# Two-layer decoder with short-convolution and mLSTM mixers and gated feed-forward

A Trainium2 kernel in raw Bass, and a series of changes to it. Each change is traced through the code, then its result is given.

Weights arrive by DMA in blocks through the four slots of `raw`; the Scalar and Vector engines split each block into `w_hi` and `w_lo`, and the Tensor engine multiplies these with split activations in `x_hi`/`x_lo` or `z_hi`/`z_lo`. Results land in eight PSUM banks, four for each half of the sequence, and the Vector engine empties them into `y`, `us`, `conv_in`, `big` or `v_sb`. The feed-forward has six parts, of which the four middle ones run in a `Fori` loop of `LOOPED` trips on every engine. Order between engines comes from counting semaphores: a `Counts` object per compute engine turns increments into wait targets, and inside the loop the target grows by a fixed number per trip. At the end output rows pass through three slots of `big`, each with its own `out_done` semaphore.

## The inputs

The reference program's inputs, by name, type and shape:

~~~text
x: float32 [1, 1024, 1024]
p: float32 [2, 1, 1024, 256]
norm_mix_pre: float32 [2, 1024]
norm_mix_post: float32 [2, 1024]
norm_ffn_pre: float32 [2, 1024]
norm_ffn_post: float32 [2, 1024]
sc_w_in: float32 [1, 1024, 3072]
sc_w_conv: float32 [1, 3, 1024]
sc_w_out: float32 [1, 1024, 1024]
ml_w_in: float32 [1, 1024, 3080]
ml_gate_bias: float32 [1, 8]
ml_head_norm: float32 [1, 1024]
ml_w_out: float32 [1, 1024, 1024]
ffn_w_up: float32 [2, 1024, 5632]
ffn_w_conv: float32 [2, 3, 2816]
ffn_w_down: float32 [2, 2816, 1024]
ple_norm_gate: float32 [2, 1024]
ple_w_gate: float32 [2, 1024, 1024]
ple_w_proj: float32 [2, 256, 1024]
ple_norm_out: float32 [2, 1024]
~~~

## The kernel

This version passes the check below. Parts that the changes do not touch are left out, as marked.

~~~python
import concourse.bass as bass
from concourse import mybir
from contextlib import ExitStack
FP32 = mybir.dt.float32
FP32R = mybir.dt.float32r
ALU = mybir.AluOpType
ACT = mybir.ActivationFunctionType
P = 128
D = 1024
SEQ = 1024
DEPTH = 2
PD = 256
MLSTM_GATES = 3072
HEADS = 4
QKH = 128
VH = 256
FF = 2816
EPS = 1e-6
HALF = SEQ // 2
BLOCKW = 512
DT = D // P
SLOTS = 8
RAWS = 4
CH = SEQ // P
ONES = 1024.0
FIRST_TILES = 2
PARTS = 1 + (FF // P - FIRST_TILES) // 4
LOOPED = PARTS - 2
PER_PART = {"w_hi": 24, "w_lo": 24, "block_used": 14, "acc": 32, "bank_free": 32, "halo": 8, "tap": 24, "gelu": 8,
            "act_prod": 8, "z_hi": 8, "z_ready": 8}
class Plan:
    def __init__(self):
        self.groups = []
        self.block0 = []
        self.at = {}
        self.used0 = []
        self.z0 = []
        self.blocks = self.used = self.z = 0
    def add(self, key, k):
        self.at[key] = len(self.groups)
        self.groups.append(k)
        self.block0.append(self.blocks)
        self.used0.append(self.used)
        self.z0.append(self.z)
        self.blocks += k
        self.used += k - 1 if k == SLOTS else 0
        self.z += 2 * {"b": 4, "o": 4, "up": 2}.get(key[1], 0)
def make_plan():
    plan = Plan()
    for layer in range(DEPTH):
        for part in range(2):
            for kind in ("c", "u", "b") if layer == 0 else ("qk", "v", "o"):
                plan.add((layer, kind, part), DT)
            for g in range(2):
                plan.add((layer, "mix", part, g), 4)
        plan.add((layer, "up", 0, 0), DT)
        for g in range(2):
            plan.add((layer, "down", 0, g), FIRST_TILES)
        for part in range(1, PARTS):
            for g in range(2):
                plan.add((layer, "up", part, g), DT)
            for g in range(2):
                plan.add((layer, "down", part, g), 4)
        for g in range(2):
            plan.add((layer, "proj", g), PD // P)
        for g in range(2):
            plan.add((layer, "gate", g), DT)
    return plan
class Counts:
    def __init__(self, sems):
        self.sems = sems
        self.n = {}
        self.per = None
        self.i = None
    def value(self, name, back=0):
        n = self.n.get(name, 0) - back
        if self.per is None or not self.per.get(name, 0):
            return max(n, 0)
        return self.i * self.per[name] + n
    def up(self, name):
        self.n[name] = self.n.get(name, 0) + 1
        return self.sems[name], 1
    def next(self, name, k=1):
        self.n[name] = self.n.get(name, 0) + k
        return self.sems[name], self.value(name)
    def now(self, name, back=0):
        return self.sems[name], self.value(name, back)
    def skip(self, name, k=1):
        self.n[name] = self.n.get(name, 0) + k
    def enter(self, i):
        self.per, self.i = PER_PART, i
    def leave(self, trips):
        self.n = {k: v + (trips - 1) * self.per.get(k, 0) for k, v in self.n.items()}
        self.per = self.i = None
GATE_ABS, GATE_ROWS_DONE, GATE_COLUMNS_DONE, GATE_EXPS = 13, 22, 28, 5
SEMS = ("pow_in w_hi w_lo block_used acc bank_free sq_tmp sq_sum norm_col norm_c1 norm_c2 norm_diag norm_row rs "
        "x_old x_t x_new x_hi x_ready halo tap cu gelu act_prod z_hi z_ready p_t p_hi p_lo sig gated "
        "const const_t const_c xin_t xin_ss xin_hi xin_ready "
        "gate_w gate_acc gate_ev gate_step gate_e gate_t "
        "core_a core_d core_e core_sw core_num core_u core_r core_den c_upd0 c_upd core_hn core_ss core_rstd "
        "core_h2 core_ht core_h out_t out_c").split()
def decoder_kernel(nc, x, p, norm_mix_pre, norm_mix_post, norm_ffn_pre, norm_ffn_post, sc_w_in, sc_w_conv,
                   sc_w_out, ml_w_in, ml_gate_bias, ml_head_norm, ml_w_out, ffn_w_up, ffn_w_conv, ffn_w_down,
                   ple_norm_gate, ple_w_gate, ple_w_proj, ple_norm_out, out):
    plan = make_plan()
    ctx = ExitStack()
    with ctx:
        def sb(name, shape, dt=FP32):
            return ctx.enter_context(nc.sbuf_tensor(name, shape, dt))
        S = {name: ctx.enter_context(nc.semaphore(name)) for name in SEMS}
        raw_in = [ctx.enter_context(nc.semaphore(f"raw_in{i}")) for i in range(RAWS)]
        x_in = [ctx.enter_context(nc.semaphore(f"x_in{i}")) for i in range(CH)]
        const_in = ctx.enter_context(nc.semaphore("const_in"))
        gate_w_in = ctx.enter_context(nc.semaphore("gate_w_in"))
        p_in = ctx.enter_context(nc.semaphore("p_in"))
        out_done = [ctx.enter_context(nc.semaphore(f"out_done{i}")) for i in range(3)]
        raw = sb("raw", [P, RAWS, BLOCKW])
        w_hi = sb("w_hi", [P, SLOTS, BLOCKW], FP32R)
        w_lo = sb("w_lo", [P, SLOTS, BLOCKW], FP32R)
        x_hi = sb("x_hi", [P, DT, SEQ], FP32R)
        x_lo = sb("x_lo", [P, DT, SEQ], FP32R)
        z_hi = sb("z_hi", [P, 4, SEQ], FP32R)
        z_lo = sb("z_lo", [P, 4, SEQ], FP32R)
        y = sb("y", [P, DT, SEQ])
        rs = sb("rs", [P, SEQ])
        ident = sb("ident", [P, P])
        ones = sb("ones", [P, P])
        gains = sb("gains", [P, 260])
        small = sb("small", [P, 304])
        mask = sb("mask", [P, P])
        big = sb("big", [P, 4, SEQ])
        area = sb("area", [P, 8 * 2 * (VH + 1)])
        us = sb("us", [P, 2, HALF])
        core = sb("core", [P, 2562])
        psum = ctx.enter_context(nc.psum_tensor("psum", [P, 8, BLOCKW], FP32))
        rs_post = area[:, 0:512]
        sq = area[:, 512:1536].rearrange("p (h n) -> p h n", h=2)
        x_old = area[:, 1536:2560].rearrange("p (b n) -> p b n", b=2)
        xn = area[:, 2560:3584].rearrange("p (b n) -> p b n", b=2)
        sqt = area[:, 3584:4096]
        v_sb = area[:, :].rearrange("p (c j e) -> p c j e", c=CH, j=2)
        diag = core[:, 0:512]
        conv_in = core[:, 512:1540].rearrange("p (b n) -> p b n", b=2)
        halo_keep = core[:, 1540:1548].rearrange("p (t n) -> p t n", t=4)
        v_tmp = big[:, 0, :].rearrange("p (b n) -> p b n", b=2)
        p_rows = big[:, 1:3, :].rearrange("p a n -> p (a n)").rearrange("p (c f) -> p c f", c=CH)
        conv_out = big
        out_rows = big[:, 1:4, :]
        sqt_core = us[:, 0, 0:VH]
        rows = core[:, 0:1024]
        state = core[:, 1024:1538].rearrange("p (j e) -> p j e", j=2)
        dmat = core[:, 1538:1666]
        sw = core[:, 1666:1794]
        qw = core[:, 1794:1922]
        kw = core[:, 1922:2050]
        hn = core[:, 2050:2306]
        hn2 = core[:, 2306:2562]
        rows2 = y[:, 6, :]
        pow_in = small[:, 288:296]
        minus_half = small[:, 296:304]
        gate_raw = small[:, 160:224].rearrange("p (k c) -> p k c", k=DT)
        gate_g = small[:, 224:288].rearrange("p (k c) -> p k c", k=DT)
        zf_hi = z_hi[:, :, :].rearrange("p a n -> p (a n)")[:, 0:DT * 68].rearrange("p (k c) -> p k c", k=DT)
        zf_lo = z_lo[:, :, :].rearrange("p a n -> p (a n)")[:, 0:DT * 68].rearrange("p (k c) -> p k c", k=DT)
        c1 = small[:, 0:4]
        c2 = small[:, 4:8]
        c2_pre = small[:, 8:16]
        ss_in = small[:, 16:24]
        dec = small[:, 24:25]
        den = small[:, 25:26]
        ss_raw = small[:, 144:152]
        rden = small[:, 26:27]
        hss = small[:, 27:28]
        hrstd = small[:, 28:29]
        bias_i = small[:, 29:30]
        bias_f = small[:, 30:31]
        head_gain = small[:, 32:40]
        m_state = small[:, 40:48]
# ... lines 179 to 181 left out
        NORMS = [norm_mix_pre, norm_mix_post, norm_ffn_pre, norm_ffn_post, ple_norm_gate, ple_norm_out]
        SC_COL, HN_COL, FF_COL = 96, 120, 128
        def norm_col(which, layer, t=0):
            return (which * DEPTH + layer) * DT + t
        def sc_col(tap, t):
            return SC_COL + tap * DT + t
        def ff_col(layer, tap, t):
            return FF_COL + (layer * 3 + tap) * (FF // P) + t
        def half(h):
            return slice(h * HALF, (h + 1) * HALF)
# ... lines 192 to 219 left out
        def gain_of(key, k):
            which = {"c": 0, "u": 0, "b": 0, "qk": 0, "v": 0, "o": 0, "up": 2, "gate": 4}.get(key[1])
            return None if which is None else norm_col(which, key[0], k)
        def body_keys(layer, part):
            return [(layer, "up", part, 0), (layer, "up", part, 1), (layer, "down", part, 0), (layer, "down", part, 1)]
# ... lines 225 to 283 left out
        def feed_part(e, layer, part):
            keys = body_keys(layer, part)
            for n, key in enumerate(keys):
                if part == PARTS - 1 and n == 3:
                    break
                e.empty(key, 0)
                e.splits(keys[n + 1] if n < 3 else (layer, "up", part + 1, 0))
                e.empty(key, 1)
        def boundary(e, layer, done, key0, key1, post):
            blocks = [(key0, k) for k in range(plan.groups[plan.at[key0]])]
            e.empty(done, 0)
            for b in blocks[:4]:
                e.split(*b)
            e.norm(rs_post, c2)
            if key0[1] == "proj":
                e.p_split(0)
            e.renew(layer, post, 0, blocks[4:])
            e.empty(done, 1)
            e.norm(rs[:, half(0)], c2_pre[:, 0:4])
            e.norm(rs_post, c2)
            if key0[1] == "proj":
                e.p_split(1)
            e.renew(layer, post, 1, [(key1, k) for k in range(plan.groups[plan.at[key1]])])
            e.empty(key0, 0)
            e.norm(rs[:, half(1)], c2_pre[:, 4:8])
        def last_branch(key):
            return key[1] == "gate" or (key[1] == "mix" and key[2] == 1) or (key[1] == "down" and key[2] == PARTS - 1)
        def is_loop(key):
            return key[1] in ("up", "down") and 1 <= key[2] < PARTS - 1
        class Common:
            def __init__(self, engine, compute):
                self.eng, self.nc = engine, compute
                self.c = Counts(S)
                self.i = 0
            def splits(self, key):
                for k in range(plan.groups[plan.at[key]]):
                    self.split(key, k)
            def loop(self, trips, body):
                with self.eng.Fori(0, trips) as i:
                    self.i = i
                    self.c.enter(i)
                    body()
                self.i = 0
                self.c.leave(trips)
            def split(self, key, k):
                pass
            def norm(self, dst, factors):
                pass
            def p_split(self, h):
                pass
            def gates(self):
                pass
            def store(self, h):
                pass
        with nc.Block() as block:
            @block.sync
            def _(sp):
                def load(key, k, i=0):
                    b = plan.block0[plan.at[key]] + k
                    if b >= RAWS:
                        sp.wait_ge(S["w_lo"], i * PER_PART["w_lo"] + b - RAWS + 1)
                    src = block_source(key, k, i)
                    dst = raw[:, b % RAWS, :]
                    if len(src.shape) == 3:
                        dst = dst.rearrange("p (s c) -> p s c", s=2)
                    sp.dma_start(dst, src).then_inc(raw_in[b % RAWS], 16)
                def group(key, i=0):
                    for k in range(plan.groups[plan.at[key]]):
                        load(key, k, i)
                for tb in range(CH):
                    sp.dma_start(y[:, tb, :], x[0, tb * P:(tb + 1) * P, :]).then_inc(x_in[tb], 16)
# ... lines 355 to 376 left out
                for layer in range(DEPTH):
# ... lines 378 to 385 left out
                    for g in range(2):
                        group((layer, "down", 0, g))
                    sp.wait_ge(S["bank_free"], 8 * plan.at[(layer, "up", 0, 0)] + 1)
                    sp.dma_start(p_rows, p[layer, 0].rearrange("(c q) f -> q c f", q=P)).then_inc(p_in, 16)
                    with sp.Fori(0, LOOPED) as i:
# ... lines 391 to 398 left out
                for tb in range(CH):
                    sp.wait_ge(S["out_c"], 2 * tb + 2)
                    sp.dma_start(out[0, tb * P:(tb + 1) * P, :], out_rows[:, tb % 3, :]).then_inc(out_done[tb % 3], 16)
                for s in range(3):
                    sp.wait_ge(out_done[s], 16 * len(range(s, CH, 3)))
            @block.tensor
            def _(pe):
                c = Counts(S)
                def bank_free(n, h, t, i=0):
                    pe.wait_ge(S["bank_free"], i * PER_PART["bank_free"] + 8 * n + 4 * h + t + 1)
                def gemm(key, h, i=0, ready=None, extra=None):
                    n = plan.at[key]
                    b0, K = plan.block0[n], plan.groups[n]
                    src_hi, src_lo = (z_hi, z_lo) if key[1] in ("mix", "down", "proj") else (x_hi, x_lo)
                    for k in range(K):
                        if extra:
                            extra(k)
                        if h == 0:
                            pe.wait_ge(S["w_lo"], i * PER_PART["w_lo"] + b0 + k + 1)
                        if ready:
                            ready(k)
                        slot = (b0 + k) % SLOTS
                        for t in range(4):
# ... lines 422 to 430 left out
                            if k == K - 1:
                                ins.then_inc(S["acc"], 1)
                            elif h == 1 and t == 3 and K == SLOTS:
                                ins.then_inc(S["block_used"], 1)
                def z_ready(key, h, i=0):
                    layer, kind, part, g = key
                    if g == 1:
                        return None
                    per = 4 if kind == "mix" else 2
                    maker = {("mix", 0): "b", ("mix", 1): "o"}.get((kind, layer))
                    def ready(k):
                        m = plan.at[(layer, maker, part) if maker else (layer, "up", part, k // 2)]
                        pe.wait_ge(S["z_ready"], i * PER_PART["z_ready"] + plan.z0[m] + h * per + k % per + 1)
                    return ready
                def group(key, i=0):
                    for h in range(2):
                        gemm(key, h, i, z_ready(key, h, i) if key[1] in ("mix", "down") else None)
                def norm_sums(h, bank, adds):
                    pe.wait_ge(S["sq_sum"], adds)
                    for j in range(4):
                        ins = nc.tensor.matmul(psum[:, bank, j:j + 1], sq[:, h, j * P:(j + 1) * P], ones[:, 0:1],
                                               start=True, stop=True)
                    ins.then_inc(*c.up("norm_col"))
                def norm_spread(bank):
                    pe.wait_ge(*c.next("norm_diag"))
                    nc.tensor.matmul(psum[:, bank, :], ones[:, :], diag, start=True, stop=True).then_inc(
                        *c.up("norm_row"))
                def rs_read(k):
                    pe.wait_ge(S["rs"], k)
                def p_transpose(h):
                    for f in range(2):
                        for j in range(4):
                            ins = nc.tensor.transpose(psum[:, 4 * h + 2 + f, j * P:(j + 1) * P],
                                                      p_rows[:, 4 * h + j, f * P:(f + 1) * P], ident[:, :])
                        ins.then_inc(*c.up("p_t"))
                def turn(nth, done, key0):
                    n = plan.at[done]
                    K = plan.groups[n]
                    proj = key0[1] == "proj"
                    def x_ready(h):
                        if proj:
                            return None
                        return lambda k: pe.wait_ge(S["x_ready"], 2 * DT * nth + DT * h + k + 1)
                    def post0(k):
                        if k == K - 2:
                            bank_free(n, 0, 3)
                            norm_sums(0, 0, 28 * nth + 10)
                        if k == K - 1:
                            norm_spread(0)
                            if proj:
                                pe.wait_ge(p_in, 16 * (done[0] + 1))
                                p_transpose(0)
# ... lines 483 to 502 left out
                def gates_pe():
                    bank_free(plan.at[(1, "qk", 0)], 0, 1)
                    pe.wait_ge(*c.next("gate_w"))
                    for h in range(2):
                        for k in range(DT):
                            for step, (w, m) in enumerate(((zf_hi, x_hi), (zf_hi, x_lo), (zf_lo, x_hi))):
                                ins = nc.tensor.matmul(psum[0:68, h, :], w[:, k, :], m[:, k, half(h)],
                                                       start=(k == 0 and step == 0), stop=(k == DT - 1 and step == 2))
                        ins.then_inc(*c.up("gate_acc"))
                    pe.wait_ge(*c.next("gate_ev", 4))
# ... lines 513 to 645 left out
            def _(act):
                class Scalar(Common):
                    norms = 0
                    def banks(self, key, h, t):
                        self.eng.wait_ge(S["bank_free"], self.i * PER_PART["bank_free"] + 8 * plan.at[key] + 4 * h + t + 1)
# ... lines 651 to 667 left out
                    def split(self, key, k):
                        n = plan.at[key]
                        b = plan.block0[n] + k
                        old = b - SLOTS
                        if old >= 0:
                            m = max(g for g in range(len(plan.groups)) if plan.block0[g] <= old)
                            kk = old - plan.block0[m]
                            if plan.groups[m] == SLOTS and kk < SLOTS - 1:
                                self.eng.wait_ge(S["block_used"], self.i * PER_PART["block_used"] + plan.used0[m] + kk + 1)
                            else:
                                self.eng.wait_ge(S["acc"], self.i * PER_PART["acc"] + 8 * m + 8)
                        self.eng.wait_ge(raw_in[b % RAWS], self.i * (16 * PER_PART["w_lo"] // RAWS) + 16 * (b // RAWS + 1))
                        g = gain_of(key, k)
                        self.nc.activation(w_hi[:, b % SLOTS, :], raw[:, b % RAWS, :], ACT.Copy,
                                           scale=1.0 if g is None else gains[:, g:g + 1]).then_inc(*self.c.up("w_hi"))
                    def row(self, dst):
                        bank = ([6, 7] + 5 * [0, 4, 5, 0] + [0, 4])[self.norms]
                        self.norms += 1
                        act.wait_ge(*self.c.next("norm_row"))
                        nc.scalar.activation(dst, psum[:, bank, :], ACT.Copy).then_inc(*self.c.up("rs"))
                    def norm(self, dst, factors):
                        bank = ([6, 7] + 5 * [0, 4, 5, 0] + [0, 4])[self.norms]
                        act.wait_ge(*self.c.next("norm_col"))
                        nc.scalar.activation(c1, psum[:, bank, 0:4], ACT.Copy).then_inc(*self.c.up("norm_c1"))
                        self.row(dst)
                    def square(self, src, h, t):
                        self.eng.wait_ge(*self.c.now("sq_sum"))
                        self.nc.activation(sq[:, h, :] if t == 0 else sqt, src, ACT.Square).then_inc(*self.c.up("sq_tmp"))
                        if t > 0:
                            self.c.skip("sq_sum")
                    def z_part(self, zt, h, b):
                        self.eng.wait_ge(*self.c.next("act_prod"))
                        self.nc.activation(z_hi[:, zt, half(h)], us[:, b, :], ACT.Copy).then_inc(*self.c.up("z_hi"))
                    def empty(self, key, h):
# ... lines 702 to 706 left out
                        elif kind == "gate":
                            for t in range(5):
# ... lines 709 to 712 left out
                                if t > 0:
                                    self.eng.wait_ge(*self.c.next("gated"))
                                    self.square(y[:, 4 * key[2] + t - 1, half(h)], h, 4 * key[2] + t - 1)
                        elif kind == "b":
# ... lines 717 to 726 left out
                        elif kind == "up":
                            self.c.skip("tap", 4)
                            for j in range(2):
                                self.eng.wait_ge(*self.c.next("tap"))
                                self.nc.activation(v_tmp[:, j, :], v_tmp[:, j, :], ACT.Gelu_apprx_tanh).then_inc(
                                    *self.c.up("gelu"))
                            for j in range(2):
                                self.z_part(2 * key[3] + j, h, j)
                    def renew(self, layer, which, h, blocks, final=False):
                        for k in range(DT):
                            self.eng.wait_ge(*self.c.next("x_new"))
                            if not final:
                                nc.scalar.activation(x_hi[:, k, half(h)], xn[:, k % 2, :], ACT.Copy).then_inc(
                                    *self.c.up("x_hi"))
                                self.square(xn[:, k % 2, :], h, k)
                            if k >= 2 and k - 2 < len(blocks):
                                self.split(*blocks[k - 2])
                        for b in blocks[6:]:
                            self.split(*b)
                    def p_split(self, h):
                        for f in range(2):
                            act.wait_ge(*self.c.next("p_t"))
                            nc.scalar.activation(z_hi[:, f, half(h)], psum[:, 4 * h + 2 + f, :], ACT.Copy).then_inc(
                                *self.c.up("p_hi"))
                    def gates(self):
                        act.wait_ge(S["gate_step"], GATE_ABS)
                        a = y[0:4, 3, :]
                        nc.scalar.activation(a, a, ACT.Exp, scale=-1.0).then_inc(*self.c.up("gate_e"))
                        act.wait_ge(*self.c.now("gate_e"))
                        nc.scalar.activation(a, a, ACT.Ln, bias=1.0).then_inc(*self.c.up("gate_e"))
                        act.wait_ge(S["gate_step"], GATE_ROWS_DONE)
                        for dst, src, scale in ((rows[32:36, :], y[0:4, 1, :], 1.0), (rows[64:68, :], y[0:4, 2, :], 1.0),
                                                (rows2[32:36, :], y[0:4, 5, :], -1.0)):
                            nc.scalar.activation(dst, src, ACT.Exp, scale=scale).then_inc(*self.c.up("gate_e"))
# ... lines 761 to 787 left out
            def _(dve):
                class Vector(Common):
                    def acc(self, key, h, t):
                        self.eng.wait_ge(S["acc"], self.i * PER_PART["acc"] + 8 * plan.at[key] + 4 * h + t + 1)
                        return psum[:, 4 * h + t, :]
                    def column(self, key, tap, t):
                        layer, _, part, g = key
                        c0 = ff_col(layer, tap, (0 if part == 0 else FIRST_TILES + 4 * (part - 1)) + 2 * g + t)
                        return gains[:, c0:c0 + 1] if isinstance(self.i, int) else gains[:, bass.ds(self.i * 4 + c0, 1)]
# ... lines 797 to 816 left out
                    def spread(self, factors):
                        nc.vector.tensor_tensor(diag.rearrange("p (j n) -> p j n", j=4),
                                                ident[:, :].unsqueeze(1).to_broadcast([P, 4, P]),
                                                factors.unsqueeze(2).to_broadcast([P, 4, P]),
                                                ALU.mult).then_inc(*self.c.up("norm_diag"))
                        dve.wait_ge(*self.c.next("rs"))
                    def norm(self, dst, factors):
                        dve.wait_ge(*self.c.next("norm_c2"))
                        self.spread(factors)
                    def split(self, key, k):
                        b = plan.block0[plan.at[key]] + k
                        self.eng.wait_ge(*self.c.next("w_hi"))
                        g = gain_of(key, k)
                        w, hi = raw[:, b % RAWS, :], w_hi[:, b % SLOTS, :].bitcast(FP32)
                        if g is None:
                            ins = self.nc.tensor_tensor(w_lo[:, b % SLOTS, :], w, hi, ALU.subtract)
                        else:
                            ins = self.nc.scalar_tensor_tensor(w_lo[:, b % SLOTS, :], w, gains[:, g:g + 1], hi,
                                                               ALU.mult, ALU.subtract)
                        ins.then_inc(*self.c.up("w_lo"))
                    def add_squares(self, h, t):
                        if t == 0:
                            self.c.skip("sq_tmp")
                            return
                        self.eng.wait_ge(*self.c.next("sq_tmp"))
                        self.eng.wait_ge(*self.c.now("sq_sum"))
                        self.nc.tensor_tensor(sq[:, h, :], sq[:, h, :], sqt, ALU.add).then_inc(*self.c.up("sq_sum"))
                    def empty(self, key, h):
                        kind, c, w = key[1], self.c, self.nc
                        wait = self.eng.wait_ge
                        rsh = rs[:, half(h)]
                        if kind in ("mix", "down"):
                            for t in range(4):
                                bank = self.acc(key, h, t)
                                tile = y[:, 4 * key[3] + t, half(h)]
                                if key[2] == 0:
                                    w.tensor_copy(tile, bank).then_inc(*c.up("bank_free"))
                                else:
                                    wait(*c.now("bank_free", 3))
                                    w.tensor_tensor(tile, bank, tile, ALU.add).then_inc(*c.up("bank_free"))
                                if last_branch(key) and t > 0:
                                    self.add_squares(h, 4 * key[3] + t - 1)
                            if last_branch(key):
                                self.add_squares(h, 4 * key[3] + 3)
                        elif kind == "proj":
                            wait(*c.now("x_t"))
                            for t in range(4):
                                bank = self.acc(key, h, t)
                                w.tensor_copy(y[:, 4 * key[2] + t, half(h)], bank).then_inc(*c.up("bank_free"))
                        elif kind == "gate":
                            for t in range(6):
# ... lines 868 to 879 left out
                        elif kind == "c":
                            wait(*c.now("act_prod"))
                            for t in range(4):
                                bank = self.acc(key, h, t)
                                w.tensor_tensor(conv_out[:, t, half(h)], bank, rsh, ALU.mult).then_inc(
                                    *c.up("bank_free"))
                        elif kind == "u":
                            for t in range(4):
# ... lines 888 to 890 left out
                                if h == 0:
                                    w.memset(cu[:, 0:2], 0.0).then_inc(*c.up("halo"))
                                else:
                                    w.tensor_copy(cu[:, 0:2], halo_keep[:, t, :]).then_inc(*c.up("halo"))
                                w.tensor_tensor(cu[:, 2:2 + HALF], bank, rsh, ALU.mult).then_inc(*c.up("bank_free"))
                                wait(*c.now("bank_free"))
                                w.tensor_tensor(cu[:, 2:2 + HALF], cu[:, 2:2 + HALF], res, ALU.mult).then_inc(*c.up("cu"))
                                wait(*c.now("cu"))
                                w.tensor_copy(halo_keep[:, t, :], cu[:, HALF:HALF + 2]).then_inc(*c.up("halo"))
                                tile = 4 * key[2] + t
                                col = [gains[:, sc_col(tap, tile):sc_col(tap, tile) + 1] for tap in range(3)]
# ... lines 902 to 906 left out
                        elif kind == "b":
                            wait(*c.now("cu"))
                            for t in range(5):
                                if t < 4:
                                    bank = self.acc(key, h, t)
                                    if t == 0:
                                        wait(*c.now("z_ready"))
                                    elif t >= 2:
                                        wait(*c.now("z_ready"))
                                    w.tensor_tensor(us[:, t % 2, :], bank, rsh, ALU.mult).then_inc(*c.up("bank_free"))
                                if t >= 1:
                                    wait(*c.now("bank_free", 1 if t < 4 else 0))
                                    w.tensor_tensor(us[:, (t - 1) % 2, :], us[:, (t - 1) % 2, :],
                                                    conv_out[:, t - 1, half(h)], ALU.mult).then_inc(*c.up("act_prod"))
                                    c.skip("z_ready")
                        elif kind == "up":
                            wait(*c.now("tap"))
                            for j in range(2):
                                g_in = conv_in[:, j, :]
                                if h == 0:
                                    w.memset(g_in[:, 0:2], 0.0).then_inc(*c.up("halo"))
                                else:
                                    w.tensor_copy(g_in[:, 0:2], g_in[:, HALF:HALF + 2]).then_inc(*c.up("halo"))
                            wait(*c.now("halo"))
                            for j in range(2):
                                bank = self.acc(key, h, j)
                                w.tensor_tensor(conv_in[:, j, 2:2 + HALF], bank, rsh, ALU.mult).then_inc(
                                    *c.up("bank_free"))
                            wait(*c.now("z_ready"))
                            for j in range(2):
                                bank = self.acc(key, h, 2 + j)
                                w.tensor_tensor(us[:, j, :], bank, rsh, ALU.mult).then_inc(*c.up("bank_free"))
                            wait(*c.now("bank_free", 2))
                            for j in range(2):
                                w.tensor_scalar(v_tmp[:, j, :], conv_in[:, j, 0:HALF], self.column(key, 0, j), None,
                                                ALU.mult).then_inc(*c.up("tap"))
                            for tap in (1, 2):
                                for j in range(2):
                                    wait(*c.now("tap", 1))
                                    w.scalar_tensor_tensor(v_tmp[:, j, :], conv_in[:, j, tap:tap + HALF],
                                                           self.column(key, tap, j), v_tmp[:, j, :], ALU.mult,
                                                           ALU.add).then_inc(*c.up("tap"))
                            for j in range(2):
                                wait(*c.next("gelu"))
                                w.tensor_tensor(us[:, j, :], us[:, j, :], v_tmp[:, j, :], ALU.mult).then_inc(
                                    *c.up("act_prod"))
                            c.skip("z_ready", 2)
                        elif kind == "qk":
                            wait(*c.now("act_prod"))
                            for t in range(4):
                                bank = self.acc(key, h, t)
                                w.scalar_tensor_tensor(big[:, t, half(h)], bank, 1.0 if t < 2 else QKH ** -0.5, rsh,
                                                       ALU.mult, ALU.mult).then_inc(*c.up("bank_free"))
                        elif kind == "v":
                            wait(*c.now("c_upd"))
                            wait(*c.now("core_sw"))
                            for t in range(4):
                                bank = self.acc(key, h, t)
                                w.tensor_scalar(v_sb[:, 4 * h + t, :, 0:VH], bank.rearrange("p (j e) -> p j e", j=2),
                                                c2_pre[:, 4 * h + t:4 * h + t + 1], ONES, ALU.mult,
                                                ALU.mult).then_inc(*c.up("bank_free"))
                        elif kind == "o":
                            if h == 0:
                                wait(*c.now("core_h"))
                            for t0 in (0, 2):
                                wait(*c.now("z_ready"))
                                for t in (t0, t0 + 1):
                                    bank = self.acc(key, h, t)
                                    w.tensor_tensor(us[:, t % 2, :], bank, rsh, ALU.mult).then_inc(*c.up("bank_free"))
                                for t in (t0, t0 + 1):
                                    wait(*c.next("sig"))
                                    w.scalar_tensor_tensor(us[:, t % 2, :], us[:, t % 2, :], 1.0,
                                                           big[:, t // 2 + 2 * (t % 2), half(h)], ALU.add,
                                                           ALU.mult).then_inc(*c.up("act_prod"))
                                    c.skip("z_ready")
                    def renew(self, layer, which, h, blocks, final=False):
                        c = self.c
                        for k in range(DT):
                            g = norm_col(which, layer, k)
                            tile = y[:, k, half(h)]
                            if not final:
                                dve.wait_ge(*c.now("x_ready", 1 if k else 0))
                                dve.wait_ge(*c.now("sq_tmp"))
                            else:
                                dve.wait_ge(*c.now("x_new"))
                            nc.vector.scalar_tensor_tensor(xn[:, k % 2, :], tile, gains[:, g:g + 1], rs_post, ALU.mult,
                                                           ALU.mult).then_inc(*c.up("x_t"))
                            if not final and k > 0:
                                self.add_squares(h, k - 1)
                            dve.wait_ge(*c.now("x_t"))
                            dve.wait_ge(*c.next("x_old"))
                            nc.vector.tensor_tensor(tile if final else xn[:, k % 2, :], xn[:, k % 2, :],
                                                    x_old[:, k % 2, :], ALU.add).then_inc(*c.up("x_new"))
                            c.skip("x_ready")
                            if k >= 2 and k - 2 < len(blocks):
                                self.split(*blocks[k - 2])
                        if not final:
                            self.add_squares(h, DT - 1)
                        for b in blocks[6:]:
                            self.split(*b)
                    def p_split(self, h):
                        for f in range(2):
                            dve.wait_ge(*self.c.next("p_hi"))
                            nc.vector.tensor_tensor(z_lo[:, f, half(h)], psum[:, 4 * h + 2 + f, :],
                                                    z_hi[:, f, half(h)].bitcast(FP32), ALU.subtract).then_inc(
                                *self.c.up("p_lo"))
                    def gates(self):
                        c, v = self.c, nc.vector
                        g0 = norm_col(0, 1)
                        v.tensor_tensor(gate_g, gate_raw, gains[:, g0:g0 + DT].unsqueeze(2).to_broadcast([P, DT, 8]),
                                        ALU.mult).then_inc(*c.up("gate_step"))
                        v.memset(zf_hi.bitcast(FP32), 0.0).then_inc(*c.up("gate_step"))
                        v.memset(zf_lo.bitcast(FP32), 0.0).then_inc(*c.up("gate_step"))
# ... lines 1020 to 1125 left out
                    def store(self, h):
                        for e in range(8 * h, 8 * h + 8):
                            tb = e // 2
                            if tb >= 3 and e % 2 == 0:
                                dve.wait_ge(out_done[tb % 3], 16 * (tb // 3))
                            dve.wait_ge(*self.c.next("out_t"))
                            nc.vector.tensor_copy(out_rows[:, tb % 3, (e % 2) * HALF:(e % 2 + 1) * HALF],
                                                  psum[:, e % 4, :]).then_inc(*self.c.up("out_c"))
                stages(Vector(dve, nc.vector))
            @block.gpsimd
            def _(pool):
                class Pool(Common):
# ... lines 1138 to 1151 left out
                    def factors(self, dst, sums, eps, name):
                        n = sums.shape[1]
                        nc.gpsimd.tensor_scalar(pow_in[:, 0:n], sums, eps, None, ALU.add).then_inc(*self.c.up("pow_in"))
                        pool.wait_ge(*self.c.now("pow_in"))
                        nc.gpsimd.tensor_tensor(dst, pow_in[:, 0:n], minus_half[:, 0:n], ALU.pow).then_inc(
                            *self.c.up(name))
                    def norm(self, dst, factors):
                        pool.wait_ge(*self.c.next("norm_c1"))
                        self.factors(factors, c1, D * EPS * ONES, "norm_c2")
                    def empty(self, key, h):
                        n = {"up": 2, "b": 4, "o": 4}.get(key[1], 0)
                        for t in range(n):
                            zt = 2 * key[3] + t if key[1] == "up" else t
                            self.eng.wait_ge(*self.c.next("z_hi"))
                            self.nc.tensor_tensor(z_lo[:, zt, half(h)], us[:, t % 2, :],
                                                  z_hi[:, zt, half(h)].bitcast(FP32), ALU.subtract).then_inc(
                                *self.c.up("z_ready"))
                    def renew(self, layer, which, h, blocks, final=False):
# ... lines 1170 to 1185 left out
                    def core(self, part, h, nxt):
                        for _ in range(8):
                            pool.wait_ge(*self.c.next("core_ss"))
                            self.factors(hrstd, hss, VH * EPS, "core_rstd")
                stages(Pool(pool, nc.gpsimd))
_INS = ["x", "p", "norm_mix_pre", "norm_mix_post", "norm_ffn_pre", "norm_ffn_post", "sc_w_in", "sc_w_conv", "sc_w_out",
        "ml_w_in", "ml_gate_bias", "ml_head_norm", "ml_w_out", "ffn_w_up", "ffn_w_conv", "ffn_w_down",
        "ple_norm_gate", "ple_w_gate", "ple_w_proj", "ple_norm_out"]
def kernel(**inputs):
# ... lines 1195 to 1199 left out
    for name in _INS:
        a = np.ascontiguousarray(inputs[name])
        arrays[f"in_{name}"] = a
        args.append(nc.dram_tensor(f"in_{name}", a.shape, mybir.dt.from_np(a.dtype), kind="ExternalInput").ap())
    out = nc.dram_tensor("out", (1, SEQ, D), FP32, kind="ExternalOutput").ap()
# ... lines 1205 to 1207 left out
~~~

## The check

Each version is built for the chip and then run in the instruction-level simulator with its race detector on. The run must end, and the outputs must be finite and agree with the reference within bounds. A version can fail by a data race (a PSUM bank conflict among them), a semaphore race, a deadlock, NaN or inf, wrong values, a read of memory that it has not written, or a refusal by the build. The simulator fills memory that was never written with NaN and refuses most reads of bytes that still belong to an earlier tile.

## Change 1, to the kernel above

This one passes the check and is taken as given; some later changes start from it.

~~~diff
--- before.py
+++ after.py
@@ -113,7 +113,7 @@
         const_in = ctx.enter_context(nc.semaphore("const_in"))
         gate_w_in = ctx.enter_context(nc.semaphore("gate_w_in"))
         p_in = ctx.enter_context(nc.semaphore("p_in"))
-        out_done = [ctx.enter_context(nc.semaphore(f"out_done{i}")) for i in range(3)]
+        out_done = [ctx.enter_context(nc.semaphore(f"out_done{i}")) for i in range(4)]
         raw = sb("raw", [P, RAWS, BLOCKW])
         w_hi = sb("w_hi", [P, SLOTS, BLOCKW], FP32R)
         w_lo = sb("w_lo", [P, SLOTS, BLOCKW], FP32R)
~~~

## Change 2, on top of change 1

~~~diff
--- before.py
+++ after.py
@@ -26,8 +26,7 @@
 FIRST_TILES = 2
 PARTS = 1 + (FF // P - FIRST_TILES) // 4
 LOOPED = PARTS - 2
-PER_PART = {"w_hi": 24, "w_lo": 24, "block_used": 14, "acc": 32, "bank_free": 32, "halo": 8, "tap": 24, "gelu": 8,
-            "act_prod": 8, "z_hi": 8, "z_ready": 8}
+PER_PART = {"w_lo": 24, "block_used": 14, "acc": 32, "bank_free": 32, "z_ready": 8}
 class Plan:
     def __init__(self):
         self.groups = []
@@ -70,6 +69,7 @@
     def __init__(self, sems):
         self.sems = sems
         self.n = {}
+        self.start = {}
         self.per = None
         self.i = None
     def value(self, name, back=0):
@@ -87,11 +87,17 @@
         return self.sems[name], self.value(name, back)
     def skip(self, name, k=1):
         self.n[name] = self.n.get(name, 0) + k
-    def enter(self, i):
-        self.per, self.i = PER_PART, i
+    def measure(self, body):
+        was = dict(self.n)
+        body()
+        self.per = {k: v - was.get(k, 0) for k, v in self.n.items()}
+        self.n = was
     def leave(self, trips):
         self.n = {k: v + (trips - 1) * self.per.get(k, 0) for k, v in self.n.items()}
         self.per = self.i = None
+class Nothing:
+    def __getattr__(self, name):
+        return lambda *a, **k: self
 GATE_ABS, GATE_ROWS_DONE, GATE_COLUMNS_DONE, GATE_EXPS = 13, 22, 28, 5
 SEMS = ("pow_in w_hi w_lo block_used acc bank_free sq_tmp sq_sum norm_col norm_c1 norm_c2 norm_diag norm_row rs "
         "x_old x_t x_new x_hi x_ready halo tap cu gelu act_prod z_hi z_ready p_t p_hi p_lo sig gated "
@@ -319,9 +325,12 @@
                 for k in range(plan.groups[plan.at[key]]):
                     self.split(key, k)
             def loop(self, trips, body):
-                with self.eng.Fori(0, trips) as i:
-                    self.i = i
-                    self.c.enter(i)
+                engine, compute = self.eng, self.nc
+                self.eng = self.nc = Nothing()
+                self.c.measure(body)
+                self.eng, self.nc = engine, compute
+                with engine.Fori(0, trips) as i:
+                    self.i = self.c.i = i
                     body()
                 self.i = 0
                 self.c.leave(trips)
~~~

The change replaces `enter` with `measure`, which runs the loop body once against `Nothing` to obtain per-trip counts, and keeps five names in `PER_PART`. Two things are to be checked: whether the dry run emits no instruction and leaves no state changed other than `per`, and whether the measured counts equal each semaphore's real increments per trip for every name that `value` scales.

While `measure` runs the body, `self.eng` and `self.nc` are one `Nothing`, whose every attribute is a lambda that returns the object. `self.eng.wait_ge(...)` and `self.nc.activation(...).then_inc(...)` thus emit nothing. The loop's printed paths go through these two: `split`, `z_part`, `acc`, Pool's `empty`, Scalar's "up" branch, and Vector's "up" and "down" branches by `w = self.nc` and `wait = self.eng.wait_ge`. `self.n = was` puts the counts back, and `loop` restores both handles before `Fori`.

One body splits 8 + 4 + 4 + 8 = 24 blocks, so `w_hi` and `w_lo` measure 24. Its four "up" calls give Vector `halo` 8, `tap` 4 x 6 = 24, `gelu` 8 and `act_prod` 8; `bank_free` is 16 there plus 16 from four "down" calls, 32. Scalar's `skip("tap", 4)` and two `next` also make 24, and `z_hi` and `z_ready` come to 8. These equal the increments of a trip, and `leave` adds three more trips. The direct lookups read `w_lo`, `block_used`, `acc`, `bank_free` and `z_ready`, the five names kept.

Verdict: it passes the check.

Result: the version passed the check.

## Change 3, on top of change 1

~~~diff
--- before.py
+++ after.py
@@ -26,8 +26,7 @@
 FIRST_TILES = 2
 PARTS = 1 + (FF // P - FIRST_TILES) // 4
 LOOPED = PARTS - 2
-PER_PART = {"w_hi": 24, "w_lo": 24, "block_used": 14, "acc": 32, "bank_free": 32, "halo": 8, "tap": 24, "gelu": 8,
-            "act_prod": 8, "z_hi": 8, "z_ready": 8}
+PER_PART = {"w_lo": 24, "block_used": 14, "acc": 32, "bank_free": 32, "z_ready": 8}
 class Plan:
     def __init__(self):
         self.groups = []
@@ -92,6 +91,9 @@
     def leave(self, trips):
         self.n = {k: v + (trips - 1) * self.per.get(k, 0) for k, v in self.n.items()}
         self.per = self.i = None
+class Nothing:
+    def __getattr__(self, name):
+        return lambda *a, **k: self
 GATE_ABS, GATE_ROWS_DONE, GATE_COLUMNS_DONE, GATE_EXPS = 13, 22, 28, 5
 SEMS = ("pow_in w_hi w_lo block_used acc bank_free sq_tmp sq_sum norm_col norm_c1 norm_c2 norm_diag norm_row rs "
         "x_old x_t x_new x_hi x_ready halo tap cu gelu act_prod z_hi z_ready p_t p_hi p_lo sig gated "
~~~

The change removes `w_hi`, `halo`, `tap`, `gelu`, `act_prod` and `z_hi` from `PER_PART` and adds a class `Nothing`, while `loop` still calls `enter`. Two things are to be checked: whether `value` gives waits on these semaphores inside `Fori` the right target on every trip, and whether `leave` carries their counts correctly to the waits after the loop.

`loop` calls `self.c.enter(i)`, so inside `Fori` `self.per` is `PER_PART`, and `value` returns the bare `n` for a name that has no entry. The plan puts 8 + 8 + 4 = 20 z tiles ahead of part 1 in layer 0. Pool's first `self.eng.wait_ge(*self.c.next("z_hi"))` of the body therefore asks for 21 on all four trips, while trip 0 alone raises `z_hi` to 28.

On trip 1 that wait is already met, and the subtract writes `z_lo[:, 0, half(0)]`. Pool's last wait of trip 0, target 28, stands only behind the "up" products. The "down" product of trip 0 reads that same half through `src_lo`, and no wait orders its read before the write: a data race. The `tap` and `act_prod` targets are frozen too, but Vector first waits in `self.acc` for the "down" banks and Scalar's `split` for their `acc`, so Pool arrives first.

`leave` adds 0 for `z_hi`, giving 28 where four trips make 52; those waits come only after the loop.

Verdict: it fails with a data race.

Result: the version failed with a data race.

~~~text
RaceCondition: Single-core race (core 0)
WRITE(z_lo) without proper synchronization with prior op READ(z_lo) which is PE instruction #2308, but this WRITE is only synchronized with PE instructions through #2297.
Prior Instruction I-3679 :  PE Matmult out=[dt.float32@psum_set+1536:[[4096, 128], [1, 512]]] in=[dt.float32r@z_lo_set:[[4096, 128], [1, 512]], dt.float32r@w_hi_set+2432:[[4096, 128], [1, 128]]] start_tensor_calc=False stop_tensor_calc=False tile_size=(128, 128) tile_position=(0, 0) 
Current Instruction I-16934 :  PL TensorTensor wait:S[z_hi]>=21 out=[dt.float32r@z_lo_set:[[4096, 128], [1, 512]]] in=[dt.float32@us_set:[[1024, 128], [1, 512]], dt.float32@z_hi_set:[[4096, 128], [1, 512]]] op=AluOpType.subtract  update:S[z_ready]++1
~~~

## Change 4, on top of change 2

~~~diff
--- before.py
+++ after.py
@@ -995,7 +995,6 @@
                             tile = y[:, k, half(h)]
                             if not final:
                                 dve.wait_ge(*c.now("x_ready", 1 if k else 0))
-                                dve.wait_ge(*c.now("sq_tmp"))
                             else:
                                 dve.wait_ge(*c.now("x_new"))
                             nc.vector.scalar_tensor_tensor(xn[:, k % 2, :], tile, gains[:, g:g + 1], rs_post, ALU.mult,
~~~

The change removes the Vector engine's wait on `sq_tmp` ahead of its write to `xn` in `renew`. Two things are to be checked: whether at `k == 2` the Scalar engine's `square` of tile 0 has finished reading `xn[:, 0, :]` before it is overwritten, and whether for later `k` the waits in `add_squares` order each overwrite of `xn` after the `square` that reads it.

For tile `k` the Scalar engine issues the activation into `x_hi[:, k, half(h)]` and behind it `self.square(xn[:, k % 2, :], h, k)`, whose one signal is `sq_tmp`. At `k == 2` Vector overwrites `xn[:, 0, :]`. Its wait is `x_ready` with `back` 1 after two skips, so tile 0's count: the one on which the Tensor engine takes tile 0 of `x_hi` and `x_lo`. On the Scalar queue that covers the `x_hi` activation; no printed line makes it cover the square one place later. At `k == 1`, `add_squares(h, 0)` only did `self.c.skip("sq_tmp")`. The Trainium skill, page "Trainium Architecture — The Big Picture", says that engines run in parallel and synchronize only through semaphores, so the write can land while the square of tile 0 still reads `xn[:, 0, :]`: a data race.

For `k >= 3`, step `k - 1` ran `add_squares(h, k - 2)`, and its `self.c.next("sq_tmp")` counts the square of tile `k - 2`, which read the slot now reused. Those overwrites are ordered; the one at `k == 2` is not.

Verdict: it fails with a data race.

Result: the version failed with a data race.

~~~text
RaceCondition: Single-core race (core 0)
WRITE(area) without proper synchronization with prior op READ(area) which is Activation instruction #126, but this WRITE is only synchronized with Activation instructions through #125.
Prior Instruction I-10263 : ACT Activation wait:S[sq_sum]>=10 out=[dt.float32@area_set+512:[[4112, 128], [1, 512]]] in=[dt.float32@area_set+2560:[[4112, 128], [1, 512]], 0, 1, 0] func=ActivationFunctionType.Square  update:S[sq_tmp]++1
[cut]
~~~
